# A change to a kernel

A Trainium2 kernel in Tile. Each change is traced through the code before it is run; then its result is given, and at the end why.

## The inputs

From the reference program:

~~~python
D_MODEL = 1024
BATCH = 1
SEQ = 512
DEPTH = 2
N_EVEN = (DEPTH + 1) // 2
N_ODD = DEPTH // 2
HG_HEADS = 4
HG_DK = 128
HG_DV = 128
HG_WIDTH = HG_HEADS * HG_DK
HG_CHUNK = 32
CV_CH = D_MODEL - HG_HEADS * HG_DV
CV_K = 31
IN_COLS = 4 * HG_WIDTH + 2 * CV_CH
POOL_WINDOWS = (2, 4, 8, 16)
POOL_GROUPS = len(POOL_WINDOWS)
POOL_CH = D_MODEL // POOL_GROUPS
MEM_LEN = 256
XA_HEADS = 4
XA_DH = D_MODEL // XA_HEADS
D_FF = -(-(8 * D_MODEL) // (3 * 256)) * 256
ALPHA = (2 * DEPTH) ** 0.25
BETA = (8 * DEPTH) ** -0.25
LN_EPS = 1e-5
RMS_EPS = 1e-6
N_A_LAYERS = DEPTH // 2
N_B_LAYERS = DEPTH - N_A_LAYERS
GLA_HEADS = 4
GLA_KEY_DIM = D_MODEL // 2
GLA_VAL_DIM = D_MODEL
GLA_HK = GLA_KEY_DIM // GLA_HEADS
GLA_HV = GLA_VAL_DIM // GLA_HEADS
GLA_GATE_RANK = 16
GLA_GATE_NORM = 16.0
GLA_CHUNK = 64
A_PROJ = 2 * GLA_KEY_DIM + 2 * GLA_VAL_DIM + GLA_GATE_RANK
SWA_HEAD_DIM = 64
SWA_Q_HEADS = D_MODEL // SWA_HEAD_DIM
SWA_GROUP = 8
SWA_KV_HEADS = SWA_Q_HEADS // SWA_GROUP
def setup_inputs(seed=0):
    out = dict(first_inputs(seed))
    for name, value in second_inputs(seed + 1).items():
        if name != "x":
            out[name + "_2"] = value
    return out
def setup_inputs(seed=0):
    import zlib
    import numpy as np
    out = dict(_drawn_inputs(seed))
    spreads = {}
    factors = {'lb_param': 4.502,
     'mem_ln_g': 8.0,
     'mem_ln_b': 3.469,
     'hg_norm_g': 8.0,
     'cv_b': 5.804,
     'cv_ln_g': 8.0,
     'cv_ln_b': 8.0,
     'pool_scale': 6.3,
     'a_onorm_2': 4.872,
     'kv_norm_2': 8.0,
     'b_sinks_2': 35.172,
     'ln_mlp_2': 3.784,
     'ln_final_2': 7.449}
    for name, (base, spread) in spreads.items():
        noise = np.random.default_rng([zlib.crc32(name.encode()), seed]).standard_normal(out[name].shape)
        drawn = base * np.exp(spread * noise) if base else spread * noise
        out[name] = __import__('jax').numpy.asarray(drawn.astype(out[name].dtype))
    for name, factor in factors.items():
        out[name] = (out[name] * factor).astype(out[name].dtype)
    return out
~~~

## The kernel

This version passes the check below. Parts that the changes do not touch are left out, as marked.

~~~python
from contextlib import ExitStack, contextmanager
import numpy as np
import concourse.bass as bass
import concourse.bacc as bacc
import concourse.tile as tile
from concourse import mybir
from concourse.bass_utils import run_bass_kernel_spmd
F32 = mybir.dt.float32
F32R = mybir.dt.float32r
I32 = mybir.dt.int32
AF = mybir.ActivationFunctionType
ALU = mybir.AluOpType
AX = mybir.AxisListType
ALPHA = 4.0 ** 0.25
LN_EPS = 1e-5
RMS_EPS = 1e-6
HG_SCALE_KEYS = 128
D_FF = 2816
IDENT = 0
TRI = 128
REV = 256
POOLR = 384
NCONST = 448
TRI_B = 448
REV_B = 576
NSHAPE = 704
EACH = ((0,), (1,), (2,), (3,))
HALVES = ((0, 1), (2, 3))
BIAS_W = 384
def shape_constants():
    c = np.zeros((128, NSHAPE), np.float32)
    i = np.arange(128)
    c[:, IDENT:IDENT + 128] = np.eye(128)
    for size, tri, rev in ((32, TRI, REV), (64, TRI_B, REV_B)):
        same = (i[:, None] // size) == (i[None, :] // size)
        c[:, tri:tri + 128] = same & (i[:, None] <= i[None, :])
        c[:, rev:rev + 128] = same & (i[:, None] > i[None, :])
    for g, w in enumerate((2, 4, 8, 16)):
        c[:, POOLR + 16 * g:POOLR + 16 * g + 16] = 1.0 / np.minimum(np.arange(1, 17), w)
    return c
def bucket_onehot():
    m = np.arange(BIAS_W)
    dist = 255 - m
    n = np.maximum(dist, 0)
    large = 16 + (np.log(np.maximum(n, 1) / 16) / np.log(128 / 16) * 16).astype(np.int32)
    bucket = np.where(n < 16, n, np.minimum(large, 31)).astype(np.int32)
    valid = (dist >= 0) & (dist < 128)
    c = np.zeros((33, BIAS_W), np.float32)
    c[bucket[valid], m[valid]] = 1.0
    c[32, ~valid] = 1.0
    return c
class Net:
    def __init__(self, tc, a, ctx):
        self.tc, self.nc, self.a = tc, tc.nc, a
        pool = lambda name, bufs, **kw: ctx.enter_context(tc.tile_pool(name=name, bufs=bufs, **kw))
        self.const = pool("const", 1)
        self.wp = pool("wp", 4)
        self.rawp = pool("rawp", 3)
        self.big = pool("big", 16)
        self.work = pool("work", 2)
# ... lines 61 to 65 left out
        self.consts = self.const.tile([128, NCONST], F32, name="consts")
        nc.sync.dma_start(self.consts, a["consts"][:, :NCONST])
        self.ident = self.consts[:, IDENT:IDENT + 128]
        self.half = self.const.tile([128, 8], F32, name="half")
        nc.gpsimd.memset(self.half, -0.5)
        self.r = []
        for t in range(4):
            self.r.append(self.const.tile([128, 1024], F32, name=f"r{t}"))
# ... lines 74 to 77 left out
    def later(self, by):
        p = self.tc.cur_priority
        self.tc.cur_priority = p + by
        yield
        self.tc.cur_priority = p
    def nm(self, s):
        self.n += 1
        return f"{s}_{self.n}"
    def slot(self, shape, dt=F32, name="s"):
        return self.big.tile(shape, dt, tag="big", name=self.nm(name))
    def wt(self, shape, tag, dt=F32, bufs=2):
        return self.work.tile(shape, dt, tag=tag, name=self.nm(tag), bufs=bufs)
    def st(self, shape, tag, bufs=3):
        return self.small.tile(shape, F32, tag=tag, name=self.nm(tag), bufs=bufs)
    def bank(self, shape):
        return self.mm.tile(shape, F32, tag="mm", name=self.nm("mm"))
    def xbank(self, shape):
        return self.aux.tile(shape, F32, tag="aux", name=self.nm("aux"))
    def bload(self, dst, ap):
        self.nc.gpsimd.dma_start(dst, ap.unsqueeze(0).broadcast_to(list(dst.shape)))
    def bcast(self, ap, tag, width):
        t = self.work.tile([128, width], F32, tag=tag, name=self.nm(tag), bufs=2)
        self.bload(t, ap)
        return t
    def bslot(self, ap):
        t = self.slot([128, 1024], name="gain")
        self.bload(t, ap)
        return t
    def tmp(self):
        return self.wt([128, 512], "tmp", bufs=3)
    def split(self, hi, lo, src):
        self.nc.scalar.activation(hi, src, AF.Copy)
        self.nc.vector.tensor_tensor(lo, src, hi.bitcast(F32), ALU.subtract)
    def chunk(self, W, c0, w=512, k0=0, nk=8, ahead=150, gain=None):
        nc = self.nc
        units = []
        with self.tc.high_priority(offset=ahead):
            for k in range(k0, k0 + nk, 2):
                raw = self.rawp.tile([128, 2, w], F32, tag="raw", name=self.nm("raw"))
                nc.sync.dma_start(
                    raw, W[k * 128:(k + 2) * 128, c0:c0 + w].rearrange("(k p) c -> p k c", p=128))
                u = self.wp.tile([128, 2, 2, w], F32R, tag="w", name=self.nm("w"))
                if gain is None:
                    self.split(u[:, 0], u[:, 1], raw)
                else:
                    for i in range(2):
                        g = gain[:, k + i:k + i + 1]
                        nc.scalar.activation(u[:, 0, i], raw[:, i], AF.Identity, scale=g)
                        nc.vector.scalar_tensor_tensor(u[:, 1, i], raw[:, i], g, u[:, 0, i].bitcast(F32),
                                                       ALU.mult, ALU.subtract)
                units.append(u)
        return units
    def mm3(self, ps, lh, ll, rh, rl, start, stop):
        nc = self.nc
        nc.tensor.matmul(ps, lh, rh, start=start, stop=False)
        nc.tensor.matmul(ps, lh, rl, start=False, stop=False)
        nc.tensor.matmul(ps, ll, rh, start=False, stop=stop)
    def lin_a(self, xT, W, c0, evac, w=512, halves=False, width=512, **kw):
        units = kw.pop("units", None) or self.chunk(W, c0, w, **kw)
        nf = w // 128
        spans = [(0, width // 2), (width // 2, width)] if halves else [(0, width)]
        for t0, t1 in spans:
            ps = [self.bank([128, t1 - t0]) for _ in range(nf)]
            for k in range(8):
                u = units[k // 2]
                xh, xl = xT(k)
                for f in range(nf):
                    sl = slice(f * 128, f * 128 + 128)
                    self.mm3(ps[f], u[:, 0, k % 2, sl], u[:, 1, k % 2, sl],
                             xh[:, t0:t1], xl[:, t0:t1], k == 0, k == 7)
            for f in range(nf):
                evac(f, ps[f], t0, t1)
    def mm_b(self, ps, tiles, xT, units, ks, nk):
        for k in ks:
            u = units[k // 2]
            xh, xl = xT(k)
            for i, t in enumerate(tiles):
                tk = slice(t * 128, t * 128 + 128)
                self.mm3(ps[i], xh[:, tk], xl[:, tk], u[:, 0, k % 2], u[:, 1, k % 2], k == 0, k == nk - 1)
    def lin_b(self, xT, W, c0, evac, w=512, k0=0, nk=8, groups=((0, 1, 2, 3),), **kw):
        units = self.chunk(W, c0, w, k0, nk, **kw)
        for tiles in groups:
            ps = [self.bank([128, w]) for _ in tiles]
            self.mm_b(ps, tiles, xT, units, range(nk), nk)
            for i, t in enumerate(tiles):
                evac(t, ps[i])
    def pair_view(self, hi, lo):
        return lambda k: (hi[k // 4][:, k % 4, :], lo[k // 4][:, k % 4, :])
    def new_xT(self, name="xT", n=2):
        hi = [self.slot([128, 4, 512], F32R, name + "h") for _ in range(n)]
        lo = [self.slot([128, 4, 512], F32R, name + "l") for _ in range(n)]
        return hi, lo
    def transpose4(self, src):
        ps = self.xbank([128, 4, 128])
        for j in range(4):
            self.nc.tensor.transpose(ps[:, j, :], src[:, j * 128:j * 128 + 128], self.ident)
        return ps
    def to_T(self, src, hi, lo, t, half):
        ps = self.transpose4(src)
        tk = slice(t * 128, t * 128 + 128)
        self.split(hi[half][:, :, tk], lo[half][:, :, tk], ps)
    def rstd(self, var, out, eps, scale=None):
        nc = self.nc
        n = out.shape[-1]
        if scale is None:
            nc.gpsimd.tensor_scalar(out, var, eps, None, ALU.add)
        else:
            nc.gpsimd.tensor_scalar(out, var, scale, eps, ALU.mult, ALU.add)
        nc.gpsimd.tensor_tensor(out, out, self.half[:, :n], ALU.pow)
    def ln_stats(self, parts, eps=LN_EPS):
        nc = self.nc
        st = self.st([128, len(parts), 6], "bn")
        for i, p in enumerate(parts):
            nc.vector.bn_stats(st[:, i, :], p)
        mv = self.st([128, 2], "mv")
        nc.vector.bn_aggr(mv, st)
        rs = self.st([128, 1], "rs")
        self.rstd(mv[:, 1:2], rs, eps)
        return mv, rs
    def ln_tile(self, x, g, b, dst=None):
        nc = self.nc
        dst = x if dst is None else dst
        mv, rs = self.ln_stats([x[:, :512], x[:, 512:]])
        nc.vector.scalar_tensor_tensor(dst, x, mv[:, 0:1], g, ALU.subtract, ALU.mult)
        nc.vector.scalar_tensor_tensor(dst, dst, rs[:, 0:1], b, ALU.mult, ALU.add)
    def resid(self, t, ps, c0, first=False):
        r = self.r[t][:, c0:c0 + 512]
        if first:
            self.nc.vector.scalar_tensor_tensor(r, r, ALPHA, ps, ALU.mult, ALU.add)
        else:
            self.nc.vector.tensor_tensor(r, r, ps, ALU.add)
    def hgrn_mixer(self):
        nc, a = self.nc, self.a
        W = a["ab_w_in"][0]
        hi, lo = self.new_xT()
        for t in range(4):
            for half in range(2):
                self.to_T(self.r[t][:, half * 512:half * 512 + 512], hi, lo, t, half)
        xT = self.pair_view(hi, lo)
        pack1 = self.slot([128, 4, 512], name="pack1")
        pack2 = self.slot([128, 4, 512], name="pack2")
        lb, om, hg, cg = (pack1[:, i, :] for i in range(4))
        cb = pack2[:, 2, :]
        cw, cwT = pack2[:, 3, 0:128], pack2[:, 3, 128:256]
        nc.gpsimd.dma_start(cw[0:124, :], a["cv_w"][0, :, 0, :].rearrange("j (c p) -> (j c) p", p=128))
        nc.gpsimd.dma_start(cw[124:128, :], a["cv_b"][0].rearrange("(c p) -> c p", p=128))
        cps = self.xbank([128, 128])
        nc.tensor.transpose(cps, cw, self.ident)
        nc.scalar.activation(cwT, cps, AF.Copy)
        u = self.slot([128, 4, 512], name="u")
        acc = self.slot([128, 4, 512], name="acc")
        def ev_gate(f, ps, t0, t1):
            nc.scalar.activation(u[:, f, t0:t1], ps, AF.Sigmoid)
        def ev_a(f, ps, t0, t1):
            nc.vector.tensor_tensor(u[:, f, t0:t1], u[:, f, t0:t1], ps, ALU.mult)
        self.lin_a(xT, W, 2560, ev_gate, halves=True, units=self.first)
        self.lin_a(xT, W, 2048, ev_a)
        lbr = self.slot([128, 3, 512], name="lbr")
        nc.gpsimd.dma_start(lbr, a["lb_param"].unsqueeze(0).broadcast_to([128, 3, 512]))
        nc.vector.tensor_tensor(om, lbr[:, 0], lbr[:, 1], ALU.max)
        nc.vector.tensor_tensor(om, om, lbr[:, 2], ALU.max)
        for i in range(3):
            nc.vector.tensor_tensor(lbr[:, i], lbr[:, i], om, ALU.subtract)
        nc.scalar.activation(lbr, lbr, AF.Exp)
        nc.vector.tensor_tensor(om, lbr[:, 0], lbr[:, 1], ALU.add)
        nc.vector.tensor_tensor(om, om, lbr[:, 2], ALU.add)
        nc.vector.reciprocal(om, om)
        nc.vector.tensor_tensor(lb, lbr[:, 0], om, ALU.mult)
        nc.vector.tensor_scalar(om, lb, -1.0, 1.0, ALU.mult, ALU.add)
        lf = self.slot([128, 4, 512], name="lf")
        kt = self.slot([128, 4, 512], name="kt")
        ke = self.slot([128, 4, 512], name="ke")
        def ev_f(t, ps):
            nc.scalar.activation(lf[:, t], ps, AF.Sigmoid)
            nc.scalar.activation(kt[:, t], ps, AF.Sigmoid, scale=-1.0)
            nc.vector.tensor_tensor(lf[:, t], lf[:, t], om, ALU.mult)
            nc.vector.tensor_tensor(lf[:, t], lf[:, t], lb, ALU.add)
            nc.vector.tensor_tensor(kt[:, t], kt[:, t], om, ALU.mult)
        self.lin_b(xT, W, 512, ev_f)
        for t in range(4):
            nc.scalar.activation(lf[:, t], lf[:, t], AF.Ln)
        with self.later(3000):
            self.conv(u, acc, cwT)
        qt = self.slot([128, 4, 512], name="qt")
        dec = pack2[:, 3, 256:320].rearrange("p (t h c) -> p t h c", t=4, h=4)
        for t in range(4):
            self.cums(t, lf[:, t], kt[:, t], ke[:, t], qt[:, t], dec[:, t], TRI, REV, 32)
        self.kv(0)
        self.lin_b(xT, W, 0, lambda t, ps: nc.vector.tensor_tensor(qt[:, t], qt[:, t], ps, ALU.mult))
        v = self.slot([128, 4, 512], name="v")
        self.lin_b(xT, W, 1024, lambda t, ps: nc.scalar.activation(v[:, t], ps, AF.Copy))
        g = self.slot([128, 4, 512], name="g")
        self.bload(hg, a["hg_norm_g"][0])
        def ev_g(t, ps):
            nc.scalar.activation(g[:, t], ps, AF.Silu)
            nc.gpsimd.tensor_tensor(g[:, t], g[:, t], hg, ALU.mult)
        self.masked = [pack2[:, i, :].rearrange("p (h t) -> p h t", h=4) for i in range(2)]
        nc.gpsimd.memset(pack2[:, 0:2, :], 0.0)
        col = lambda x: lambda t, h: x[:, t, h * 128:h * 128 + 128]
        self.recur(qt, kt, ke, col(v), dec, TRI, 32, 128, col(qt))
        self.lin_b(xT, W, 1536, ev_g)
        yh, yl = self.new_xT("yT")
        for t in range(4):
            nc.gpsimd.tensor_tensor(qt[:, t], qt[:, t], g[:, t], ALU.mult)
            self.to_T(qt[:, t, :], yh, yl, t, 0)
        self.bload(cg, a["cv_ln_g"][0])
        self.bload(cb, a["cv_ln_b"][0])
        for t in range(4):
            ps = self.xbank([128, 4, 128])
            for f in range(4):
                nc.tensor.transpose(ps[:, f, :], acc[:, f, t * 128:t * 128 + 128], self.ident)
            pf = ps.rearrange("p a b -> p (a b)")
            mv, rs = self.ln_stats([pf])
            cu = self.tmp()
            nc.vector.scalar_tensor_tensor(cu, pf, mv[:, 0:1], cg, ALU.subtract, ALU.mult)
            nc.vector.scalar_tensor_tensor(cu, cu, rs[:, 0:1], cb, ALU.mult, ALU.add)
            nc.scalar.activation(cu, cu, AF.Silu)
            self.to_T(cu, yh, yl, t, 1)
        lg, lb_ = self.gains("ln_mix", 0)
        yT = self.pair_view(yh, yl)
        Wo = a["ab_w_out"][0]
        self.lin_b(yT, Wo, 0, lambda t, ps: self.resid(t, ps, 0, True))
        self.lin_b(yT, Wo, 512, self.tail(512, True, (lg, lb_), self.next_split()), groups=EACH)
    def gains(self, name, l):
        return self.bcast(self.a[name + "_g"][l], "w4k", 1024), self.bcast(self.a[name + "_b"][l], "w4k", 1024)
    def tail(self, c0, first, norm, nxt):
        def ev(t, ps):
            self.resid(t, ps, c0, first)
            if norm is not None:
                self.ln_tile(self.r[t], *norm)
            nxt(t)
        return ev
    def next_split(self):
        hi, lo = self.hi, self.lo = self.new_xT()
        def nxt(t):
            for half in range(2):
                self.to_T(self.r[t][:, half * 512:half * 512 + 512], hi, lo, t, half)
        return nxt
    def next_raw(self):
        self.xraw = [self.slot([128, 4, 512], name="xraw") for _ in range(2)]
        def nxt(t):
            for half in range(2):
                ps = self.transpose4(self.r[t][:, half * 512:half * 512 + 512])
                self.nc.scalar.activation(self.xraw[half][:, :, t * 128:t * 128 + 128], ps, AF.Copy)
        return nxt
    def rms_scale(self, t):
        ss = self.st([128, 1], "ss1")
        sq = self.zbuf()
        self.nc.scalar.activation(sq, self.r[t], AF.Square, accum_out=ss)
        rs = self.st([128, 1], "rs")
        self.rstd(ss, rs, RMS_EPS, 1.0 / 1024)
        return rs, sq
    def zbuf(self):
        return self.slot([128, 1024], name="z")
    def next_rms(self, *gains):
        self.T = [self.new_xT() for _ in gains]
        self.hi, self.lo = self.T[0]
        def nxt(t):
            rs, z = self.rms_scale(t)
            for i, g in enumerate(gains):
                z = self.zbuf() if i else z
                self.nc.vector.scalar_tensor_tensor(z, self.r[t], rs, g, ALU.mult, ALU.mult)
                for half in range(2):
                    self.to_T(z[:, half * 512:half * 512 + 512], *self.T[i], t, half)
        return nxt
    def next_unit(self):
        hi, lo = self.hi, self.lo = self.new_xT()
        def nxt(t):
            rs, z = self.rms_scale(t)
            self.nc.vector.tensor_scalar(z, self.r[t], rs, None, ALU.mult)
            for half in range(2):
                self.to_T(z[:, half * 512:half * 512 + 512], hi, lo, t, half)
        return nxt
    def next_out(self, g, out):
        def nxt(t):
            rs, z = self.rms_scale(t)
            self.nc.vector.scalar_tensor_tensor(z, self.r[t], rs, g, ALU.mult, ALU.mult)
            self.nc.sync.dma_start(out[0, t * 128:(t + 1) * 128, :], z)
        return nxt
    def conv(self, u, acc, cwT):
        nc = self.nc
        for lag in range(31):
            for f in range(4):
                col = cwT[:, 4 * (30 - lag) + f:4 * (30 - lag) + f + 1]
                bias = cwT[:, 124 + f:125 + f]
                src, dst = u[:, f, :512 - lag], acc[:, f, lag:]
                if lag == 0:
                    (nc.gpsimd if f == 3 else nc.vector).tensor_scalar(dst, src, col, bias, ALU.mult, ALU.add)
                elif f == 3:
                    p = self.wt([128, 512], "conv", bufs=1)[:, lag:]
                    nc.scalar.activation(p, src, AF.Identity, scale=col)
                    nc.gpsimd.tensor_tensor(dst, dst, p, ALU.add)
                else:
                    nc.vector.scalar_tensor_tensor(dst, src, col, dst, ALU.mult, ALU.add)
    def cums(self, t, lf, kt, ke, qt, dec, tri, rev, size, scale=1.0):
        nc = self.nc
        pb = self.xbank([128, 512])
        nc.tensor.matmul(pb, self.consts[:, tri:tri + 128], lf, start=True, stop=True)
        pr = self.xbank([128, 512])
        nc.tensor.matmul(pr, self.consts[:, rev:rev + 128], lf, start=True, stop=True)
        nc.scalar.activation(qt, pb, AF.Exp, scale=scale)
        nc.scalar.activation(ke, pr, AF.Exp, scale=scale)
        nc.vector.tensor_tensor(ke, ke, kt, ALU.mult)
        nc.scalar.activation(lf, pb, AF.Exp, scale=-scale)
        nc.vector.tensor_tensor(kt, kt, lf, ALU.mult)
        pd = self.transpose4(qt)
        nc.vector.tensor_copy(dec, pd[:, :, size - 1::size])
    def recur(self, qt, kt, ke, vh, dec, tri, size, dv, out):
        states = {}
        def intra(t):
            states[t] = self.advance(t, qt, kt, ke, vh, dec, states.get(t - 1), tri, size, dv)
            return states[t]
        self.staged(range(4), intra, lambda t, got: self.readout(t, got, states.get(t - 1), vh, size, dv, out))
    def advance(self, t, qt, kt, ke, vh, dec, before, tri, size, dv):
        nc = self.nc
        nch = 128 // size
        ps = self.transpose4(qt[:, t, :])
        qT = self.tmp().rearrange("p (h t) -> p h t", h=4)
        nc.scalar.activation(qT, ps, AF.Copy)
        ps = self.transpose4(kt[:, t, :])
        kT = self.tmp().rearrange("p (h t) -> p h t", h=4)
        nc.scalar.activation(kT, ps, AF.Copy)
        sc = self.xbank([128, 4, 128])
        for h in range(4):
            nc.tensor.matmul(sc[:, h, :], kT[:, h, :], qT[:, h, :], start=True, stop=True)
        P = self.masked[t % 2]
        mask = self.consts[:, tri:tri + 128].bitcast(I32).unsqueeze(1).broadcast_to([128, 4, 128])
        nc.vector.copy_predicated(P, mask, sc)
        new = self.slot([128, nch, 4, dv], name="S")
        per = 512 // dv
# ... lines 408 to 435 left out
                starts += [new[:, c, h, :] for c in range(nch - 1)]
                nc.tensor.matmul(o, P[:, h, :], vh(t, h), start=True, stop=False)
                for c in range(nch):
                    rows = slice(c * size, c * size + size)
                    nc.tensor.matmul(o[rows, :], qT[:, h, rows], starts[c], start=False, stop=True)
            ss = self.st([128, per], "ss")
            sq = self.wt([128, 512], "conv", bufs=1)[:, :dv]
            for h in range(h0, h0 + per):
                nc.scalar.activation(sq, po[:, h - h0, :], AF.Square, accum_out=ss[:, h - h0:h - h0 + 1])
            rs = self.st([128, per], "rso")
            self.rstd(ss, rs, RMS_EPS, 1.0 / dv)
            for h in range(h0, h0 + per):
                nc.scalar.activation(out(t, h), po[:, h - h0, :], AF.Identity, scale=rs[:, h - h0:h - h0 + 1])
    def mem_norm(self):
        nc, a = self.nc, self.a
        g = self.bcast(a["mem_ln_g"], "w4k", 1024)
        b = self.bcast(a["mem_ln_b"], "w4k", 1024)
        m = self.slot([128, 2, 1024], name="mem")
        nc.sync.dma_start(m, a["mem"][0].rearrange("(t p) c -> p t c", p=128))
        memT = self.slot([128, 8, 256], name="memT")
        for t in range(2):
            self.ln_tile(m[:, t, :], g, b)
            for half in range(2):
                ps = self.transpose4(m[:, t, half * 512:half * 512 + 512])
                nc.scalar.activation(memT[:, half * 4:half * 4 + 4, t * 128:t * 128 + 128], ps, AF.Copy)
        nc.sync.dma_start(a["memT"], memT)
        return memT
    def kv(self, l):
        nc, a = self.nc, self.a
        if l == 0:
            memT = self.mem_norm()
        else:
            memT = self.slot([128, 8, 256], name="memT")
            nc.sync.dma_start(memT, a["memT"])
        mh = self.slot([128, 8, 256], F32R, "mh")
        ml = self.slot([128, 8, 256], F32R, "ml")
        self.split(mh, ml, memT)
        self.K = self.slot([128, 8, 256], name="K")
        self.V = self.slot([128, 2, 1024], name="V")
        mT = lambda k: (mh[:, k, :], ml[:, k, :])
        K, V = self.K, self.V
        for c in range(2):
            self.lin_a(mT, a["xa_wk"][l], c * 512,
                       lambda f, ps, t0, t1: nc.scalar.activation(K[:, c * 4 + f, :], ps, AF.Copy), width=256)
        for c in range(2):
            self.lin_b(mT, a["xa_wv"][l], c * 512,
                       lambda t, ps: nc.scalar.activation(V[:, t, c * 512:c * 512 + 512], ps, AF.Copy), groups=((0, 1),))
    def cross(self, l):
        nc, a = self.nc, self.a
        xT = self.pair_view(self.hi, self.lo)
        qh, ql = self.new_xT("q")
        Kh = self.slot([128, 8, 256], F32R, "Kh")
        Kl = self.slot([128, 8, 256], F32R, "Kl")
        Vh = self.slot([128, 2, 1024], F32R, "Vh")
        Vl = self.slot([128, 2, 1024], F32R, "Vl")
        self.split(Kh, Kl, self.K)
        self.split(Vh, Vl, self.V)
        def q_proj(c):
            def ev_q(f, ps, t0, t1):
                self.split(qh[c][:, f, t0:t1], ql[c][:, f, t0:t1], ps)
            self.lin_a(xT, a["xa_wq"][l], c * 512, ev_q, halves=(c == 0))
        def probs(c):
            ph = self.slot([128, 2, 2, 512], F32R, "ph")
            pl = self.slot([128, 2, 2, 512], F32R, "pl")
            def soft(t):
                tk = slice(t * 128, t * 128 + 128)
                sc = self.xbank([128, 2, 256])
                for j in range(2):
                    for d in range(2):
                        self.mm3(sc[:, j, :], qh[c][:, 2 * j + d, tk], ql[c][:, 2 * j + d, tk],
                                 Kh[:, 4 * c + 2 * j + d, :], Kl[:, 4 * c + 2 * j + d, :], d == 0, d == 1)
                mx = self.st([128, 2], "mx")
                nc.vector.reduce_max(mx, sc, axis=AX.X)
                nc.vector.tensor_scalar(mx, mx, -1.0 / 16, None, ALU.mult)
                e = self.tmp().rearrange("p (j m) -> p j m", j=2)
                sm = self.st([128, 2], "sm")
                for j in range(2):
                    nc.scalar.activation(e[:, j, :], sc[:, j, :], AF.Exp, bias=mx[:, j:j + 1], scale=1.0 / 16,
                                         accum_out=sm[:, j:j + 1])
                nc.vector.reciprocal(sm, sm)
                for j in range(2):
                    nc.vector.tensor_scalar(e[:, j, :], e[:, j, :], sm[:, j:j + 1], None, ALU.mult)
                return e
            def turn(t, e):
                tk = slice(t * 128, t * 128 + 128)
                ps = self.transpose4(e.rearrange("p a b -> p (a b)"))
                self.split(ph[:, :, :, tk], pl[:, :, :, tk], ps.rearrange("p (j m) t -> p j m t", j=2))
            self.staged(range(4), soft, turn)
            return ph, pl
        oh, ol = [None] * 2, [None] * 2
        def apply(c, ph, pl):
            oh[c] = self.slot([128, 4, 512], F32R, "oh")
            ol[c] = self.slot([128, 4, 512], F32R, "ol")
            for j in range(2):
                for d in range(2):
                    ps = self.bank([128, 512])
                    col = slice((2 * c + j) * 256 + d * 128, (2 * c + j) * 256 + d * 128 + 128)
                    for mt in range(2):
                        self.mm3(ps, Vh[:, mt, col], Vl[:, mt, col], ph[:, j, mt, :], pl[:, j, mt, :],
                                 mt == 0, mt == 1)
                    self.split(oh[c][:, 2 * j + d, :], ol[c][:, 2 * j + d, :], ps)
        q_proj(0)
        p0 = probs(0)
        q_proj(1)
        p1 = probs(1)
        apply(0, *p0)
        self.out_proj(a["xa_wo"][l], oh, ol, lambda: apply(1, *p1), True, self.gains("ln_xa", l), self.next_split)
    def staged(self, units, first, second):
        prev = None
        for u in units:
            got = first(u)
            if prev is not None:
                second(*prev)
            prev = (u, got)
        second(*prev)
    def out_proj(self, W, oh, ol, between, first, norm, nxt):
        oT = self.pair_view(oh, ol)
        units = self.chunk(W, 0)
        ps = [self.bank([128, 512]) for _ in range(4)]
        self.mm_b(ps, range(4), oT, units, range(4), 8)
        between()
        self.mm_b(ps, range(4), oT, units, range(4, 8), 8)
        for t in range(4):
            self.resid(t, ps[t], 0, first)
        self.lin_b(oT, W, 512, self.tail(512, first, norm, nxt()), groups=EACH)
    def pool_mixer(self):
        nc, a = self.nc, self.a
        ph, pl = self.new_xT("pool")
        sc = self.slot([128, 2, 512], name="psc").rearrange("p a b -> p (a b)")
        self.bload(sc, a["pool_scale"][0])
        units = []
        with self.tc.high_priority(offset=150):
            for g in range(4):
                raw = self.rawp.tile([128, 2, 256], F32, tag="raw", name=self.nm("raw"))
                nc.sync.dma_start(raw, a["pool_w"][0, g].rearrange("(k p) c -> p k c", p=128))
                u = self.wp.tile([128, 2, 2, 256], F32R, tag="w", name=self.nm("w"))
                nc.vector.tensor_tensor(raw, raw, sc[:, g * 256:g * 256 + 256].unsqueeze(1).broadcast_to([128, 2, 256]),
                                        ALU.mult)
                self.split(u[:, 0], u[:, 1], raw)
                units.append(u)
        for g, w in enumerate((2, 4, 8, 16)):
            x = self.xraw[g // 2][:, 2 * (g % 2):2 * (g % 2) + 2, :]
            buf = self.slot([128, 2, 2, 512], name="win")
            cur, lag, i = x, 1, 0
            while lag < w:
                nxt = buf[:, i]
                nc.gpsimd.tensor_copy(nxt[:, :, :lag], cur[:, :, :lag])
                (nc.gpsimd if g < 2 else nc.vector).tensor_tensor(nxt[:, :, lag:], cur[:, :, lag:], cur[:, :, :512 - lag], ALU.add)
                cur, lag, i = nxt, lag * 2, 1 - i
            head = self.tmp()[:, :32].rearrange("p (a b) -> p a b", a=2)
            rec = self.consts[:, POOLR + 16 * g:POOLR + 16 * g + 16].unsqueeze(1).broadcast_to([128, 2, 16])
            nc.gpsimd.tensor_tensor(head, cur[:, :, :16], rec, ALU.mult)
            nc.vector.scalar_tensor_tensor(cur, cur, 1.0 / w, x, ALU.mult, ALU.subtract)
            nc.gpsimd.tensor_tensor(cur[:, :, :16], head, x[:, :, :16], ALU.subtract)
            f = slice(2 * (g % 2), 2 * (g % 2) + 2)
            self.split(ph[g // 2][:, f, :], pl[g // 2][:, f, :], cur)
        lg, lb = self.gains("ln_mix", 1)
        ev = self.tail(512, True, (lg, lb), self.next_split())
        for t in range(4):
            tk = slice(t * 128, t * 128 + 128)
            for c in range(2):
                ps = self.bank([128, 2, 256])
                for j in range(2):
                    for k in range(2):
                        u = units[2 * c + j]
                        self.mm3(ps[:, j, :], ph[c][:, 2 * j + k, tk], pl[c][:, 2 * j + k, tk],
                                 u[:, 0, k], u[:, 1, k], k == 0, k == 1)
                y = ps.rearrange("p a b -> p (a b)")
                if c == 0:
                    self.resid(t, y, 0, True)
                else:
                    ev(t, y)
    def ffn(self, l, nxt):
        nc, a = self.nc, self.a
        xT = self.pair_view(self.hi, self.lo)
        lg, lb = self.gains("ln_ffn", l)
        first = True
        for b0, bw in ((0, 1024), (1024, 1024), (2048, 768)):
            nch = -(-bw // 512)
            hh, hl = self.new_xT("hid", nch)
            for c in range(nch):
                w = min(512, bw - c * 512)
                sg = self.slot([128, 4, 512], name="sg")
                self.lin_a(xT, a["ffn_wg"][l], b0 + c * 512,
                           lambda f, ps, t0, t1: nc.scalar.activation(sg[:, f, t0:t1], ps, AF.Silu),
                           w=w, halves=(first and c == 0))
                def ev_up(f, ps, t0, t1):
                    s = sg[:, f, t0:t1]
                    nc.vector.tensor_tensor(s, s, ps, ALU.mult)
                    self.split(hh[c][:, f, t0:t1], hl[c][:, f, t0:t1], s)
                self.lin_a(xT, a["ffn_wu"][l], b0 + c * 512, ev_up, w=w)
            hT = self.pair_view(hh, hl)
            last = b0 + bw == D_FF
            kw = dict(k0=b0 // 128, nk=bw // 128)
            f0 = first
            self.lin_b(hT, a["ffn_wd"][l], 0, lambda t, ps: self.resid(t, ps, 0, f0), **kw)
            if last:
                self.lin_b(hT, a["ffn_wd"][l], 512, self.tail(512, f0, (lg, lb), nxt()), groups=EACH, **kw)
            else:
                self.lin_b(hT, a["ffn_wd"][l], 512, lambda t, ps: self.resid(t, ps, 512, f0), **kw)
            first = False
    def gla(self):
        nc, a = self.nc, self.a
        W = a["a_w_in_2"][0]
        xT = self.pair_view(self.hi, self.lo)
        nc.gpsimd.dma_start(self.consts[:, TRI:TRI + 256], a["consts"][:, TRI_B:TRI_B + 256])
        pack = self.slot([128, 4, 512], name="pack")
        wg = pack[:32, 2, :]
        glT = pack[:32, 3, :]
        raw = self.rawp.tile([128, 8, 16], F32, tag="raw", name=self.nm("raw"))
        nc.gpsimd.dma_start(raw, W[:, 3072:3088].rearrange("(k p) c -> p k c", p=128))
        wz = self.slot([128, 2, 8, 128], F32R, "wz")
        nc.gpsimd.memset(wz.bitcast(F32), 0.0)
        self.split(wz[:, 0, :, :16], wz[:, 1, :, :16], raw)
        nc.gpsimd.memset(wg, 0.0)
        nc.gpsimd.memset(glT, 1.0)
        nc.gpsimd.dma_start(wg[0:16, :], a["a_w_gk2_2"][0])
        nc.gpsimd.dma_start(wg[16:17, :], a["a_b_gk_2"])
        for t0 in (0, 256):
            ps = self.bank([128, 256])
            for k in range(8):
                xh, xl = xT(k)
                self.mm3(ps, wz[:, 0, k], wz[:, 1, k], xh[:, t0:t0 + 256], xl[:, t0:t0 + 256], k == 0, k == 7)
            nc.scalar.activation(glT[:16, t0:t0 + 256], ps[:16, :], AF.Copy)
        lf = self.slot([128, 4, 512], name="lf")
        for t in range(4):
            ps = self.xbank([128, 512])
# ... lines 663 to 665 left out
            nc.scalar.activation(e, e, AF.Exp, scale=-1.0)
            nc.scalar.activation(e, e, AF.Ln, bias=1.0)
            nc.vector.scalar_tensor_tensor(lf[:, t], ps, 0.0, e, ALU.min, ALU.subtract)
        kt = self.slot([128, 4, 512], name="kt")
        ke = self.slot([128, 4, 512], name="ke")
        qt = self.slot([128, 4, 512], name="qt")
        dec = self.consts[:, POOLR:POOLR + 32].rearrange("p (t h c) -> p t h c", t=4, h=4)
        self.lin_b(xT, W, 512, lambda t, ps: nc.scalar.activation(kt[:, t], ps, AF.Copy), groups=HALVES)
        for t in range(4):
            self.cums(t, lf[:, t], kt[:, t], ke[:, t], qt[:, t], dec[:, t], TRI, REV, 64, scale=1.0 / 16)
        self.lin_b(xT, W, 0, lambda t, ps: nc.vector.scalar_tensor_tensor(
            qt[:, t], ps, 128.0 ** -0.5, qt[:, t], ALU.mult, ALU.mult))
        v = [self.slot([128, 4, 512], name="v") for _ in range(2)]
        for c in range(2):
            self.lin_b(xT, W, 1024 + 512 * c, lambda t, ps: nc.scalar.activation(v[c][:, t], ps, AF.Copy))
        on = self.bcast(a["a_onorm_2"][0], "w4k", 256)
        self.masked = [pack[:, i, :].rearrange("p (h t) -> p h t", h=4) for i in range(2)]
        nc.gpsimd.memset(pack[:, 0:2, :], 0.0)
        vh = lambda t, h: v[h // 2][:, t, (h % 2) * 256:(h % 2) * 256 + 256]
        self.recur(qt, kt, ke, vh, dec, TRI, 64, 256, vh)
        g = [self.slot([128, 4, 512], name="g") for _ in range(2)]
        for c in range(2):
            def ev_g(t, ps):
                nc.scalar.activation(g[c][:, t], ps, AF.Silu)
                gv = g[c][:, t].rearrange("p (h d) -> p h d", h=2)
                nc.gpsimd.tensor_tensor(gv, gv, on.unsqueeze(1).broadcast_to([128, 2, 256]), ALU.mult)
            self.lin_b(xT, W, 2048 + 512 * c, ev_g)
        yh, yl = self.new_xT("yT")
        for c in range(2):
# ... lines 695 to 698 left out
        Wo = a["a_w_out_2"][0]
        self.lin_b(yT, Wo, 0, lambda t, ps: self.resid(t, ps, 0))
        nxt = self.next_rms(self.bslot(a["ln_mlp_2"][0]))
        self.lin_b(yT, Wo, 512, self.tail(512, False, None, nxt), groups=EACH)
    def mlp(self, l, nxt):
        nc, a = self.nc, self.a
        xT = self.pair_view(self.hi, self.lo)
        for b in range(4):
            hh, hl = self.new_xT("hid")
            for c in range(2):
                def ev_up(f, ps, t0, t1):
                    u = self.tmp()[:, :t1 - t0]
                    nc.scalar.activation(u, ps, AF.Relu)
                    nc.vector.tensor_tensor(u, u, u, ALU.mult)
                    self.split(hh[c][:, f, t0:t1], hl[c][:, f, t0:t1], u)
                self.lin_a(xT, a["w_up_2"][l], b * 1024 + c * 512, ev_up, halves=(b == 0 and c == 0))
            hT = self.pair_view(hh, hl)
            kw = dict(k0=b * 8, nk=8)
            self.lin_b(hT, a["w_down_2"][l], 0, lambda t, ps: self.resid(t, ps, 0), **kw)
            if b == 3:
                self.lin_b(hT, a["w_down_2"][l], 512, self.tail(512, False, None, nxt()), groups=EACH, **kw)
            else:
                self.lin_b(hT, a["w_down_2"][l], 512, lambda t, ps: self.resid(t, ps, 512), **kw)
    def rel_bias(self):
        nc, a = self.nc, self.a
# ... lines 724 to 728 left out
        ps = self.xbank([16, BIAS_W])
# ... lines 730 to 734 left out
    def swa(self):
        nc, a = self.nc, self.a
        xT = self.pair_view(self.hi, self.lo)
# ... lines 738 to 742 left out
        for j in range(2):
            for e in range(2):
                nc.gpsimd.dma_start(sink[:, j, e, :], a["b_sinks_2"][0, 8 * j + e:8 * j + 8:2].unsqueeze(0).broadcast_to([128, 4]))
        nc.vector.tensor_scalar(nsink, sink, -1.0, None, ALU.mult)
        kd = self.slot([128, 4, 2, 2, 64], name="kd")
# ... lines 748 to 750 left out
        def ev_kv(t, ps):
            pk = ps[:, 0:128].rearrange("p (j d) -> p j d", j=2)
            for e in range(2):
                nc.scalar.activation(kd[:, t, :, e, :], pk, AF.Copy)
            self.split(vz[0][:, t, :, 64:128], vz[1][:, t, :, 64:128],
                       ps[:, 128:256].rearrange("p (j d) -> p j d", j=2))
        self.lin_b(xT, a["w_kv_2"], 0, ev_kv, w=256, groups=HALVES, gain=gk)
        K = self.slot([128, 2, 2, 512], F32R, "K")
        for j in range(2):
            ps = self.xbank([128, 4, 128])
            for t in range(4):
                nc.tensor.transpose(ps[:, t, :], kd[:, t, j].rearrange("p e d -> p (e d)"), self.ident)
            self.split(K[:, j, 0, :], K[:, j, 1, :], ps.rearrange("p t q -> p (t q)"))
        qh, ql = [None] * 2, [None] * 2
        oh, ol = [None] * 2, [None] * 2
        def q_proj(j):
            qh[j] = self.slot([128, 4, 512], F32R, "qh")
            ql[j] = self.slot([128, 4, 512], F32R, "ql")
            self.lin_a(xT, a["b_w_q_2"][0], 512 * j, lambda f, ps, t0, t1: self.split(
                qh[j][:, f, t0:t1], ql[j][:, f, t0:t1], ps), gain=gq)
        def attend(j):
            bias = self.load_bias(j)
            oh[j] = self.slot([128, 4, 512], F32R, "oh")
            ol[j] = self.slot([128, 4, 512], F32R, "ol")
            self.swa_heads(j, qh[j], ql[j], K, vz, bias, sink, nsink, oh[j], ol[j])
# ... lines 776 to 778 left out
        q_proj(1)
        with self.later(-60):
            attend(1)
        Wo = a["b_w_out_2"][0]
        self.out_proj(Wo, oh, ol, lambda: None, False, None,
                      lambda: self.next_rms(self.bslot(a["ln_mlp_2"][1])))
    def load_bias(self, j):
        rep = self.a["rep"]
        bias = self.slot([128, 2, 4, 256], name="bias")
        for e in range(2):
            src = bass.AP(rep.tensor, rep.offset + (8 * j + e) * 128 * BIAS_W + 127,
                          [[BIAS_W - 1, 128], [2 * 128 * BIAS_W, 4], [1, 256]])
            self.nc.gpsimd.dma_start(bias[:, e], src)
        return bias
    def swa_heads(self, j, qh, ql, K, vz, bias, sink, nsink, oh, ol):
        nc = self.nc
        po = {}
        def keys(t):
            k0 = max(t - 1, 0) * 128
            return (k0, 0, 256) if t else (k0, 128, 128)
# ... lines 799 to 825 left out
        def apply(u, s):
# ... lines 827 to 831 left out
            for kt in range(nk):
                ps = self.xbank([128, 4, 128])
                for i in range(4):
                    nc.tensor.transpose(ps[:, i, :], s[:, i, kt * 128:kt * 128 + 128], self.ident)
                self.split(p[:, 0, kt], p[:, 1, kt], ps)
            if e == 0:
                po[t] = self.bank([128, 4, 128])
            c = slice(64, 192) if e == 0 else slice(0, 128)
            for kt in range(nk):
                kb = k0 // 128 + kt
                self.mm3(po[t], vz[0][:, kb, j, c], vz[1][:, kb, j, c], p[:, 0, kt], p[:, 1, kt],
                         kt == 0 and e == 0, kt == nk - 1 and e == 1)
            if e == 1:
                self.split(oh[:, :, tk], ol[:, :, tk], po[t])
        self.staged([(t, e) for t in range(4) for e in range(2)], soft, apply)
def body(tc, a, out, stop=None):
    nc = tc.nc
    a = dict(a)
    a["rv"] = nc.dram_tensor("rv", (16, BIAS_W), F32, kind="Internal").ap()
    a["rep"] = nc.dram_tensor("rep", (16, 128, BIAS_W), F32, kind="Internal").ap()
    a["memT"] = nc.dram_tensor("memT", (128, 8, 256), F32, kind="Internal").ap()
    with ExitStack() as ctx:
        net = Net(tc, a, ctx)
        def dump():
            for t in range(4):
                nc.sync.dma_start(out[0, t * 128:(t + 1) * 128, :], net.r[t])
        net.hgrn_mixer()
        if stop == "mix0":
            return dump()
        net.cross(0)
        if stop == "xa0":
            return dump()
        net.ffn(0, net.next_raw)
        if stop == "ffn0":
            return dump()
        net.pool_mixer()
        net.kv(1)
        if stop == "mix1":
            return dump()
        net.cross(1)
        if stop == "xa1":
            return dump()
        net.ffn(1, lambda: net.next_rms(net.bslot(a["ln_mix_2"][0])))
        if stop == "ffn1":
            return dump()
        net.gla()
        if stop == "gla":
            return dump()
        net.mlp(0, net.next_unit)
        if stop == "mlp0":
            return dump()
        net.rel_bias()
        net.swa()
        if stop == "swa":
            return dump()
        net.mlp(1, lambda: net.next_out(net.bslot(a["ln_final_2"]), out))
_INS = [
    "x", "mem", "lb_param", "mem_ln_g", "mem_ln_b", "ab_w_in", "hg_norm_g", "cv_w", "cv_b", "cv_ln_g", "cv_ln_b",
    "ab_w_out", "pool_w", "pool_scale", "ln_mix_g", "ln_mix_b", "xa_wq", "xa_wk", "xa_wv", "xa_wo", "ln_xa_g",
    "ln_xa_b", "ffn_wg", "ffn_wu", "ffn_wd", "ln_ffn_g", "ln_ffn_b", "a_w_in_2", "a_w_gk2_2", "a_b_gk_2",
    "a_onorm_2", "a_w_out_2", "kv_norm_2", "w_kv_2", "b_w_q_2", "b_sinks_2", "b_w_out_2", "rel_table_2",
    "ln_mix_2", "ln_mlp_2", "w_up_2", "w_down_2", "ln_final_2",
]
def kernel(**inputs):
    nc = bacc.Bacc("TRN2", target_bir_lowering=False, num_devices=1)
    arrays = {name: np.ascontiguousarray(inputs[name]) for name in _INS}
    arrays["consts"] = shape_constants()
    arrays["onehot"] = bucket_onehot()
    aps = {name: nc.dram_tensor(f"in_{name}", v.shape, mybir.dt.from_np(v.dtype), kind="ExternalInput").ap()
           for name, v in arrays.items()}
    out = nc.dram_tensor("out_y", (1, 512, 1024), F32, kind="ExternalOutput").ap()
    with tile.TileContext(nc) as tc:
        body(tc, aps, out)
    r = run_bass_kernel_spmd(nc, [{f"in_{name}": v for name, v in arrays.items()}], core_ids=[0])
    return r.results[0]["out_y"]
~~~

## The check

Each version is built for the chip and then run in the instruction-level simulator with its race detector on. The run must end, and the outputs must be finite and agree with the reference within bounds. A version can fail by a data race, a semaphore race, a deadlock, NaN or inf, wrong values, a read of memory that it has not written, or a refusal by the build. The simulator fills memory that was never written with NaN and refuses most reads of bytes that still belong to an earlier tile. Tile gives a tile its slot at its first write; tiles of one tag take their slots in the order in which the code first writes them, while other ready work may be reordered; a deadlock over slots is found when the kernel is built. The race detector takes semaphore waits and drains, with what follows from them, as order. Queue order serves between TensorE's matmuls and transposes, except in the row-tile case below; on another engine it does not order a compute instruction's write after an earlier compute instruction's read, whatever the distance. It also counts as data races, when nothing orders them, two engines on one PSUM bank and 32-partition quadrant, reads included; two matmuls from different row tiles of one tiling mode into one bank and quadrant; and two Pool instructions in which different Q7 cores both read or both write the same 16 partitions, the cores being counted from each operand's start partition. A wait on an engine's compute instruction covers its earlier compute instructions. Most reads of SBUF or PSUM bytes last written under another tensor's name are refused, padding included.

## Change 1, to the kernel above

~~~diff
--- before.py
+++ after.py
@@ -232,6 +232,7 @@
             nc.vector.tensor_tensor(u[:, f, t0:t1], u[:, f, t0:t1], ps, ALU.mult)
         self.lin_a(xT, W, 2560, ev_gate, halves=True, units=self.first)
         self.lin_a(xT, W, 2048, ev_a)
+        mT = self.mem_T(0)
         lbr = self.slot([128, 3, 512], name="lbr")
         nc.gpsimd.dma_start(lbr, a["lb_param"].unsqueeze(0).broadcast_to([128, 3, 512]))
         nc.vector.tensor_tensor(om, lbr[:, 0], lbr[:, 1], ALU.max)
@@ -254,18 +255,18 @@
             nc.vector.tensor_tensor(lf[:, t], lf[:, t], lb, ALU.add)
             nc.vector.tensor_tensor(kt[:, t], kt[:, t], om, ALU.mult)
         self.lin_b(xT, W, 512, ev_f)
-        for t in range(4):
-            nc.scalar.activation(lf[:, t], lf[:, t], AF.Ln)
+        v = self.slot([128, 4, 512], name="v")
+        self.lin_b(xT, W, 1024, lambda t, ps: nc.scalar.activation(v[:, t], ps, AF.Copy))
+        nc.scalar.activation(lf, lf, AF.Ln)
         with self.later(3000):
             self.conv(u, acc, cwT)
         qt = self.slot([128, 4, 512], name="qt")
         dec = pack2[:, 3, 256:320].rearrange("p (t h c) -> p t h c", t=4, h=4)
         for t in range(4):
             self.cums(t, lf[:, t], kt[:, t], ke[:, t], qt[:, t], dec[:, t], TRI, REV, 32)
-        self.kv(0)
         self.lin_b(xT, W, 0, lambda t, ps: nc.vector.tensor_tensor(qt[:, t], qt[:, t], ps, ALU.mult))
-        v = self.slot([128, 4, 512], name="v")
-        self.lin_b(xT, W, 1024, lambda t, ps: nc.scalar.activation(v[:, t], ps, AF.Copy))
+        self.kv_k(0, mT)
+        self.kv_v(0, mT)
         g = self.slot([128, 4, 512], name="g")
         self.bload(hg, a["hg_norm_g"][0])
         def ev_g(t, ps):
@@ -460,7 +461,7 @@
                 nc.scalar.activation(memT[:, half * 4:half * 4 + 4, t * 128:t * 128 + 128], ps, AF.Copy)
         nc.sync.dma_start(a["memT"], memT)
         return memT
-    def kv(self, l):
+    def mem_T(self, l):
         nc, a = self.nc, self.a
         if l == 0:
             memT = self.mem_norm()
@@ -470,16 +471,17 @@
         mh = self.slot([128, 8, 256], F32R, "mh")
         ml = self.slot([128, 8, 256], F32R, "ml")
         self.split(mh, ml, memT)
-        self.K = self.slot([128, 8, 256], name="K")
-        self.V = self.slot([128, 2, 1024], name="V")
-        mT = lambda k: (mh[:, k, :], ml[:, k, :])
-        K, V = self.K, self.V
+        return lambda k: (mh[:, k, :], ml[:, k, :])
+    def kv_k(self, l, mT):
+        K = self.K = self.slot([128, 8, 256], name="K")
         for c in range(2):
-            self.lin_a(mT, a["xa_wk"][l], c * 512,
-                       lambda f, ps, t0, t1: nc.scalar.activation(K[:, c * 4 + f, :], ps, AF.Copy), width=256)
+            self.lin_a(mT, self.a["xa_wk"][l], c * 512, lambda f, ps, t0, t1: self.nc.scalar.activation(
+                K[:, c * 4 + f, :], ps, AF.Copy), width=256)
+    def kv_v(self, l, mT):
+        V = self.V = self.slot([128, 2, 1024], name="V")
         for c in range(2):
-            self.lin_b(mT, a["xa_wv"][l], c * 512,
-                       lambda t, ps: nc.scalar.activation(V[:, t, c * 512:c * 512 + 512], ps, AF.Copy), groups=((0, 1),))
+            self.lin_b(mT, self.a["xa_wv"][l], c * 512, lambda t, ps: self.nc.scalar.activation(
+                V[:, t, c * 512:c * 512 + 512], ps, AF.Copy), groups=((0, 1),))
     def cross(self, l):
         nc, a = self.nc, self.a
         xT = self.pair_view(self.hi, self.lo)
@@ -589,6 +591,8 @@
             nc.gpsimd.tensor_tensor(cur[:, :, :16], head, x[:, :, :16], ALU.subtract)
             f = slice(2 * (g % 2), 2 * (g % 2) + 2)
             self.split(ph[g // 2][:, f, :], pl[g // 2][:, f, :], cur)
+        mT = self.mem_T(1)
+        self.kv_k(1, mT)
         lg, lb = self.gains("ln_mix", 1)
         ev = self.tail(512, True, (lg, lb), self.next_split())
         for t in range(4):
@@ -605,6 +609,7 @@
                     self.resid(t, y, 0, True)
                 else:
                     ev(t, y)
+        self.kv_v(1, mT)
     def ffn(self, l, nxt):
         nc, a = self.nc, self.a
         xT = self.pair_view(self.hi, self.lo)
@@ -865,7 +870,6 @@
         if stop == "ffn0":
             return dump()
         net.pool_mixer()
-        net.kv(1)
         if stop == "mix1":
             return dump()
         net.cross(1)
~~~

### Trace

1. The hunks, in order.
- `hgrn_mixer`: `mT = self.mem_T(0)` moves ahead of `lbr`. Touches tag "big" (mem, memT, mh, ml), "w4k", aux banks, DRAM `memT`.
- `hgrn_mixer`: `v` and its `lin_b` move ahead of `Ln`; four `Ln` become one over `lf` [128, 4, 512]; `kv(0)` is replaced by `kv_k(0)`, `kv_v(0)` after the q projection. Tags "big", "w", "raw", "mm".
- `kv` is renamed `mem_T` and returns the lambda over mh, ml.
- `kv_k` and `kv_v` hold the K and V slots and the same projection loops.
- `pool_mixer`: `mem_T(1)` and `kv_k(1)` go between the window loop and the matmul loop. Tags "big", "raw", "w" (pool `wp`, 4 slots), "mm".
- `pool_mixer`: `kv_v(1)` at the end.
- `body`: `net.kv(1)` is removed.

2. Left out, among others: parts of `__init__` (sizes of `mm`, `aux`, `small`, the source of `self.first`), `advance`, `readout`. `pool("wp", 4)` and `pool("big", 16)` are printed.

3. Tag "w" in `pool_mixer`, slots. The first loop makes four tiles: `u = self.wp.tile([128, 2, 2, 256], F32R, tag="w", ...)` for g = 0, 1, 2, 3, each first written by `self.split(u[:, 0], u[:, 1], raw)`. Call them P0 to P3. They hold 4 of 4 slots once written. Their only readers are in the last loop: `u = units[2 * c + j]` in `mm3`. Trip t=0, c=0 reads P0, P1; t=0, c=1 reads P2, P3; t=1 and t=2 repeat this; t=3, c=0 is the last read of P0 and P1, t=3, c=1 the last read of P2 and P3. No slot of "w" frees before trip t=3.

4. Tag "w", the new tiles. `kv_k(1, mT)` calls `lin_a(..., width=256)`; `units` is not passed, so `self.chunk(W, c0, w)` runs with `range(0, 8, 2)` and makes four tiles of tag "w" per c, K0 to K3 for c=0 and K4 to K7 for c=1. They are written after P0 to P3 in the code, so K0 is the fifth live tile of a four-slot tag. K0's first write waits for the release of a P tile, which by step 3 needs at least trip t=3, c=0. Does that trip depend on K0 in turn?

5. Data dependence of the pool matmuls. They read ph, pl and P0 to P3, and none of these comes from K. By data alone they could be moved ahead of the `kv_k` matmuls. The question moves to the slots they need.

6. Tag "mm". `kv_k` c=0 makes `ps = [self.bank([128, t1 - t0]) for _ in range(nf)]` with nf = 512 // 128 = 4, shape [128, 256]. The first write of `ps[0]` is `mm3(ps[f], u[:, 0, k % 2, sl], ...)` at k=0 with `u = units[0]`, which is K0. The pool loop takes `ps = self.bank([128, 2, 256])`, the same tag "mm", eight tiles, all written later in the code than the eight banks of `kv_k`. Tiles of one tag are first written in code order, so the bank of trip t=0, c=0 is first written after `kv_k`'s `ps[0]`. The number of slots in `mm` does not enter this: the order alone binds.

7. The chain, closed by hand.
- K0's write `nc.scalar.activation(hi, src, AF.Copy)` needs a slot of "w".
- A slot needs the release of one of P0 to P3, which needs the matmuls of trip t=3.
- Those matmuls write an "mm" tile that comes after `kv_k`'s `ps[0]` in write order.
- The first write of `ps[0]` is a matmul that reads K0.
The chain returns to its start. Could K0 take its slot before P3? No: P3 is written earlier in the code under the same tag. `high_priority(offset=ahead)` in `chunk` moves only priority, not the write order of the tag. In the passing version `net.kv(1)` follows the whole of `pool_mixer`, so all reads of P0 to P3 precede K0's consumers and the chain is open. In the changed version it is a cycle on every schedule.

8. Tag "big" in `hgrn_mixer`, live count. After `lin_a(xT, W, 2048, ev_a)`: hi×2, lo×2, pack2, u = 6; pack1 gets its slot at the first write of om, and acc at the first write in `conv`. `mem_T(0)` adds mem, memT, mh, ml = 10; mem dies after its transposes, memT after the split and the store, leaving 8. lbr comes and goes, and pack1 makes 9. lf, kt make 11, v 12, acc 13, qt and ke 15. After `cums`, lf dies: 14; u dies at the end of `conv`: 13, if `conv` is done. K makes 14, V 15, then mh and ml die: 13. The first S in `recur` therefore meets 13, or 14 with u live. In the passing version the set at `recur` is xT 4, packs 2, acc, kt, ke, qt, v, K, V = 13, the same. The peak is 16 with u live at V, and u's release depends only on `conv`, whose acc is written earlier in tag order than qt, ke, K and V. The count fits 16 slots.

9. Tag "w4k" (bufs=2) in the earlier `mem_norm`: g and b are its first two tiles, last read by `ln_tile` at t=1, long before `self.gains("ln_mix", 0)` writes the next two. Both slots are free in time.

10. The merged `Ln`. `nc.scalar.activation(lf, lf, AF.Ln)` covers 2048 fp32 per partition in SBUF, under the 64K free size for SBUF in the Trainium skill, page "ScalarE: Activation LUTs". All four `lf[:, t]` are written by `ev_f` in `lin_b(xT, W, 512, ev_f)`, which precedes it. Its ScalarE neighbours are the copies into `v`, another tile; the vector writes to lf are a cross-engine dependence that Tile tracks on the tile. The values are those of the four separate calls.

11. Moved reads. `v[:, t]` is written for t = 0 to 3 before `recur` reads `col(v)`. DRAM `memT` is stored in `mem_T(0)` and loaded in `mem_T(1)`, still in that order. `self.K` and `self.V` are set before `cross(0)` and `cross(1)`. The lambdas use `c` inside the same trip, since `evac` is called within `lin_a` and `lin_b`. `kv_v(1, mT)` follows the last read of P0 to P3, so its eight "w" tiles alone would find slots.

12. Tag "big" in `pool_mixer`: ph×2, pl×2, memT, mh, ml, K, then hi×2, lo×2 and V come to 13 at most once psc, xraw and the win tiles are released. This tag adds no second cycle.

13. Weighing. Steps 8 to 12 close on printed lines and counts. The fault of steps 3 to 7 is certain on every schedule: four "w" slots are held until matmuls that tag "mm" orders behind a matmul needing a fifth "w" tile. A deadlock over slots is found at build time, so it comes before any race, read or value could show in the simulator. It is a cycle of waits and not a lack of space. The forecast is a deadlock at `self.kv_k(1, mT)` in `pool_mixer`.

Verdict before the run: it deadlocks (chance of passing: 4 in 100).

### Result

The version deadlocked.

~~~text
DeadlockException: Deadlock detected!
Tile w_766_6057 (needed by I-6058, InstActivation from kernel.py::109) is waiting for a slot of tag 'w' of pool 'wp' (bufs=4); all of that tag's slots are held by w_746_5978, w_748_5984, w_750_5990, w_752_5996.
Tile raw_771_6070 (needed by I-6071, InstDMACopy from kernel.py::117) is waiting for a slot of tag 'raw' of pool 'rawp' (bufs=3); all of that tag's slots are held by raw_765_6055, raw_767_6060, raw_769_6065.
Tile w4k_930_7322 (needed by I-7323, InstDMACopy from kernel.py::97) is waiting for a slot of tag 'w4k' of pool 'work' (bufs=2); all of that tag's slots are held by w4k_789_6303, w4k_790_6305.
If the tiles on a line above must be live at the same time, raise bufs= for their tag or give some of them another tag.
  line 907, in kernel: with tile.TileContext(nc) as tc:
~~~

## Trying a fix

Steps 3 to 7 found it: `w_746`, `w_748`, `w_750`, `w_752` are P0 to P3, `w_766` is K0, bufs=4. The `raw` and `w4k` lines only follow. `self.kv_k(1, mT)` must precede the writes of P0 to P3, which keeps it ahead of the pool matmuls.

~~~diff
--- before.py
+++ after.py
@@ -563,4 +563,6 @@
     def pool_mixer(self):
         nc, a = self.nc, self.a
+        mT = self.mem_T(1)
+        self.kv_k(1, mT)
         ph, pl = self.new_xT("pool")
         sc = self.slot([128, 2, 512], name="psc").rearrange("p a b -> p (a b)")
@@ -592,6 +594,4 @@
             f = slice(2 * (g % 2), 2 * (g % 2) + 2)
             self.split(ph[g // 2][:, f, :], pl[g // 2][:, f, :], cur)
-        mT = self.mem_T(1)
-        self.kv_k(1, mT)
         lg, lb = self.gains("ln_mix", 1)
         ev = self.tail(512, True, (lg, lb), self.next_split())
~~~

K0 to K7 now precede P0 to P3 in tag "w", and their readers need no pool tile, so P0 to P3 wait only for K matmuls already free to run. Tag "big" in code order peaks near 12 of 16: mh, ml, K, ph and pl, hi and lo, one xraw. `kv_v(1, mT)` still follows the last pool reads. The remaining risk is a fault hidden behind the deadlock, in `hgrn_mixer` or a race; steps 8 to 11 make that unlikely. Chance of passing: 88 in 100.

The patched version passed the check.

The pass confirms that the deadlock is gone, with `mem_T(1)` and `kv_k(1, mT)` still ahead of the pool matmuls; the patched version was not run on a chip. The patch cures the fault. It gives up early slots for the pool weights, which now follow K0 to K7. "one xraw" is miscounted: `xraw` is last read in the window loop, before hi and lo are written, so that set is 11. The "must" of the try is too strong: the message also offers a larger `bufs=` or another tag, and neither was tried.

## Why change 1 failed

The check's statement that tiles of one tag are first written in code order decides the case, applied to "w" and to "mm" together: the last reads of the four long-lived tiles write banks that come after `kv_k`'s. The message does not print the "mm" link; it follows from the code. In the original kernel `net.kv(1)` followed all of `pool_mixer`, which kept the chain open.

On a chip. The build stops while the instructions are being ordered, so no program exists and nothing reaches a chip.

The trace in hindsight. The forecast was right. Steps 3, 4, 6 and 7 decided it, and they hold. Step 3 calls the matmuls the only readers of P0 to P3, which is not exact: the subtraction in `split` reads `u[:, 0]` too. That read comes earlier, so the last reads are as the step gives them. Step 8 counts up to the first S from printed lines, but its claim that 16 slots suffice also covers the rest of `recur`, and parts of `advance` and `readout` are left out. The patched version keeps the `hgrn_mixer` hunks and the place of `kv_v(1, mT)` unchanged, and its pass settles for the check the doubts of steps 8 to 11. The trace named no second fault, and the run showed none.

To carry over. When a call that takes tiles of a tag moves between the writes of long-lived tiles of that tag and their last reads, count live tiles against `bufs`. Then check whether those last reads wait, by data or through the write order of another tag such as "mm", for the moved call's consumers.
